# A change to a kernel

A Trainium2 kernel in raw Bass. Each change is traced through the code before it is run; then its result is given, and at the end why.

## The inputs

From the reference program:

~~~python
D_MODEL = 2048
BATCH = 1
SEQ = 256
DEPTH = 1
CHUNK = 64
N_META = 16
LEFT_PAD = CHUNK - N_META
Q_BLOCK = 128
MLA_HEADS = 16
Q_LORA = 512
KV_LORA = 512
QK_NOPE = 128
QK_ROPE = 64
V_HEAD = 128
MLA_WIDTH = MLA_HEADS * V_HEAD
MLA_SCALE = (QK_NOPE + QK_ROPE) ** -0.5
RET_HEADS = 8
RET_DK = 256
RET_DV = 256
RET_WIDTH = RET_HEADS * RET_DV
ROPE_BASE = 10000.0
IN_SIZES = (Q_LORA, KV_LORA, QK_ROPE, RET_HEADS * RET_DK, RET_HEADS * RET_DK, RET_WIDTH, RET_WIDTH, D_MODEL, D_MODEL)
IN_WIDTH = sum(IN_SIZES)
N_GROUPS = 4
EXPERTS_PER_GROUP = 8
N_EXPERTS = N_GROUPS * EXPERTS_PER_GROUP
TOP_K = 2
D_FF_EXPERT = 512
MOE_BLOCK = 128
ALPHA = (2.0 * DEPTH) ** 0.25
BETA = (8.0 * DEPTH) ** -0.25
LN_EPS = 1e-5
kernel_name = 'hybrid_mla_retention_hmoe_deepnorm'
_drawn_inputs = setup_inputs
def setup_inputs(seed: int = 0) -> dict:
    key = jax.random.key(seed)
    ks = jax.random.split(key, 24)
    f32 = jnp.float32
    def nrm(k, shape, scale):
        return jax.random.normal(k, shape, f32) * scale
    return {
        'x': nrm(ks[0], (BATCH, SEQ, D_MODEL), 1.0),
        'meta': nrm(ks[1], (N_META, D_MODEL), 1.0),
        'ln_in_g': 1.0 + nrm(ks[2], (D_MODEL,), 0.02),
        'ln_in_b': nrm(ks[3], (D_MODEL,), 0.02),
        'w_in': nrm(ks[4], (DEPTH, D_MODEL, IN_WIDTH), D_MODEL ** -0.5),
        'w_uq': nrm(ks[5], (DEPTH, Q_LORA, MLA_HEADS * (QK_NOPE + QK_ROPE)), Q_LORA ** -0.5),
        'w_ukv': nrm(ks[6], (DEPTH, KV_LORA, MLA_HEADS * (QK_NOPE + V_HEAD)), KV_LORA ** -0.5),
        'cq_g': 1.0 + nrm(ks[7], (DEPTH, Q_LORA), 0.02),
        'ckv_g': 1.0 + nrm(ks[8], (DEPTH, KV_LORA), 0.02),
        'ret_gn_g': 1.0 + nrm(ks[9], (DEPTH, RET_WIDTH), 0.02),
        'w_pa': nrm(ks[10], (DEPTH, MLA_WIDTH, D_MODEL), BETA * MLA_WIDTH ** -0.5),
        'w_pb': nrm(ks[11], (DEPTH, RET_WIDTH, D_MODEL), BETA * RET_WIDTH ** -0.5),
        'w_out': nrm(ks[12], (DEPTH, D_MODEL, D_MODEL), BETA * D_MODEL ** -0.5),
        'ln1_g': 1.0 + nrm(ks[13], (DEPTH, D_MODEL), 0.02),
        'ln1_b': nrm(ks[14], (DEPTH, D_MODEL), 0.02),
        'w_group': nrm(ks[15], (DEPTH, D_MODEL, N_GROUPS), D_MODEL ** -0.5),
        'b_group': nrm(ks[16], (DEPTH, N_GROUPS), 0.01),
        'w_expert': nrm(ks[17], (DEPTH, D_MODEL, N_EXPERTS), D_MODEL ** -0.5),
        'b_expert': nrm(ks[18], (DEPTH, N_EXPERTS), 0.01),
        'w1': nrm(ks[19], (DEPTH, N_EXPERTS, D_MODEL, D_FF_EXPERT), D_MODEL ** -0.5),
        'w3': nrm(ks[20], (DEPTH, N_EXPERTS, D_MODEL, D_FF_EXPERT), D_MODEL ** -0.5),
        'w2': nrm(ks[21], (DEPTH, N_EXPERTS, D_FF_EXPERT, D_MODEL), BETA * D_FF_EXPERT ** -0.5),
        'ln2_g': 1.0 + nrm(ks[22], (DEPTH, D_MODEL), 0.02),
        'ln2_b': nrm(ks[23], (DEPTH, D_MODEL), 0.02),
    }
def setup_inputs(seed=0):
    import zlib
    import numpy as np
    out = dict(_drawn_inputs(seed))
    spreads = {}
    factors = {'w_uq': 2.671,
     'cq_g': 8.0,
     'ckv_g': 8.0,
     'ret_gn_g': 32.166,
     'b_expert': 16.603,
     'ln2_g': 22.495,
     'ln2_b': 22.981,
     'b_group': 40.806}
    for name, (base, spread) in spreads.items():
        noise = np.random.default_rng([zlib.crc32(name.encode()), seed]).standard_normal(out[name].shape)
        drawn = base * np.exp(spread * noise) if base else spread * noise
        out[name] = __import__('jax').numpy.asarray(drawn.astype(out[name].dtype))
    for name, factor in factors.items():
        out[name] = (out[name] * factor).astype(out[name].dtype)
    return out
~~~

## The kernel

This version passes the check below. Parts that the changes do not touch are left out, as marked.

~~~python
from contextlib import ExitStack
import concourse.bass as bass
from concourse import mybir
F32 = mybir.dt.float32
F32R = mybir.dt.float32r
I32 = mybir.dt.int32
U32 = mybir.dt.uint32
ALU = mybir.AluOpType
ACT = mybir.ActivationFunctionType
AXX = mybir.AxisListType.X
P = 128
D_MODEL = 2048
KD = D_MODEL // P
N_META = 16
SEQ = 256
TT = SEQ // P
LT = N_META + SEQ
X0, X1 = N_META, N_META + P
EPS = 1e-5
ALPHA = 2.0 ** 0.25
H_MLA, NOPE, ROPE, VH = 16, 128, 64, 128
RANK = 512
KR = RANK // P
MLA_SCALE = (NOPE + ROPE) ** -0.5
MLA_PAIRS = H_MLA // 2
H_RET, DK = 8, 256
RET_PAIRS = H_RET // 2
C_CQ, C_CKV, C_KR = 0, 512, 1024
LAT_BANK, SS_BANK = (0, 4), (6, 5)
C_RQ = C_KR + ROPE
C_RK, C_RV, C_RG = C_RQ + 2048, C_RQ + 4096, C_RQ + 6144
C_GA, C_GB = C_RQ + 8192, C_RQ + 10240
N_GROUPS, PER_GROUP = 4, 8
N_EXP = N_GROUPS * PER_GROUP
FF = 512
KF = FF // P
SLOTS = 64
ROUNDS = SEQ // SLOTS
U = 2048
RING1 = 4
RING2 = 8
HELD = 4
N_CKV = 0
N_CQ = N_CKV + 4
N_KR = N_CQ + 4
N_KV = N_KR + 1
N_Q = N_KV + MLA_PAIRS
N_GA = N_Q + MLA_PAIRS
N_PA = N_GA + 16
N_RET = N_PA + 16
N_GB = N_RET + 16 * RET_PAIRS
N_OUT = N_GB + 32
N_UNITS = N_OUT + 16
def need(eng, sem, value):
    if not isinstance(value, int) or value > 0:
        eng.wait_ge(sem, value)
class Chain:
    def __init__(self, eng, sem):
        self.eng, self.sem, self.count, self.shift = eng, sem, 0, 0
    def after(self, ins):
        ins.then_inc(self.sem, 1)
        self.count += 1
        self.eng.wait_ge(self.sem, self.count + self.shift)
    def enter(self, per, turn):
        self.start, self.per, self.shift = self.count, per, per * turn
    def leave(self, turns):
        assert self.count - self.start == self.per, (self.count - self.start, self.per)
        self.count, self.shift = self.start + self.per * turns, 0
def moe_trunk(nc, ins, out):
# ... lines 70 to 72 left out
    def place(name, shape, at, dtype=F32):
        size = 4
        for s in shape[1:]:
            size *= s
        assert base + at + size <= end, (name, base + at + size, end)
        return nc.alloc_sbuf_tensor_at(name, shape, dtype, offset=base + at)
    def sem(name):
        return ctx.enter_context(nc.semaphore(name))
    with ctx:
# ... lines 82 to 157 left out
        ps = ctx.enter_context(nc.psum_tensor("ps", [P, 8, 512], F32))
# ... lines 159 to 216 left out
        def rows(w, u, c0, width=512):
            return w[512 * u:512 * (u + 1), bass.ds(c0, width)].rearrange("(k p) n -> p k n", p=P)
        def unit_view(t, slot, width=512):
            return t[:, slot, 0:4 * width].rearrange("p (k n) -> p k n", k=4)
        CONSTS = [(ident[:, :], ins["ident"]), (lng[:, :], ins["ln_in_g"]),
# ... lines 222 to 226 left out
        N_CONST = len(CONSTS)
        XR = (10, 22)
        X_SPLIT = [sum(y not in XR for y in range(x)) for x in range(25)]
        PAIRS = N_EXP // 2
        SCRATCH_ROWS = 2 * SEQ
        OUTSIDE = 4 * SCRATCH_ROWS
# ... lines 233 to 278 left out
        before = place("before", [P, P], K0 + 3072)
# ... lines 280 to 288 left out
        yscr = nc.dram_tensor("yscr", (SCRATCH_ROWS, D_MODEL), F32).ap()
# ... lines 290 to 336 left out
        def split_units(turn, x):
            return (24 - len(XR)) * (turn + x // 24) + X_SPLIT[x % 24]
        def slot2(x):
            return (x + 4) % RING2
        def landed2(turn, x):
            return 16 * (24 // RING2 * turn + (x + 4) // RING2 + (slot2(x) >= 4))
        def done(eng, turn, x):
            eng.wait_ge(s_used2, 24 * turn + x + 1)
        def body(first):
            return [*range(4), *range(4, 20)] if first else [*range(-4, 20)]
        def step(x, first):
            return x if first and x < 4 else x + 4
        G_AT = (4, 6, 8, 10, 16, 18, 20, 22)
        G_FIRST = (8, 9, 10, 11, 16, 18, 20, 22)
# ... lines 351 to 364 left out
            def up(turn, x, w, e):
                v = w[bass.ds(e, 1), :, :].rearrange("a (p k) n -> p (a k) n", p=P)
                for u in range(4):
                    load(turn, x + u, v[:, 4 * u:4 * u + 4, :])
            def down(turn, x, e):
                for c in range(KF):
                    load(turn, x + c, w2[bass.ds(e, 1), P * c:P * (c + 1), :].rearrange("a p n -> p (a n)"))
            def pair(turn, p, first=False):
                up(turn, 0 if first else -4, w1, 2 * p)
                if not first:
                    down(turn, 0, 2 * p - 1)
                up(turn, 4, w3, 2 * p)
                up(turn, 8, w1, 2 * p + 1)
                down(turn, 12, 2 * p)
                up(turn, 16, w3, 2 * p + 1)
            def one_round(turn):
                pair(turn, 0, first=True)
                with sp.Fori(1, PAIRS) as p:
                    pair(turn + p, p)
                down(turn + PAIRS - 1, 20, N_EXP - 1)
# ... lines 385 to 419 left out
            def scatter(filled, par):
                pool.wait_ge(s_h1, TT)
                pool.wait_ge(s_ye[par], filled)
                pool.indirect_dma_start(yscr[:, :], bass.IndirectOffsetOnAxis(dest[0:SLOTS, par:par + 1], 0),
                                        yall[0:SLOTS, par, :], None, bounds_check=SCRATCH_ROWS - 1,
                                        oob_is_err=False).then_inc(s_scat[par], 16)
            def pairs(first, end):
                with pool.Fori(first, end) as p:
                    scatter(p, 0)
                    scatter(p, 1)
# ... lines 430 to 438 left out
            def hi(turn, x):
                if x % 24 in XR:
                    return
                act.wait_ge(s_raw2[slot2(x)], landed2(turn, x))
                if isinstance(turn, int) and 24 * turn + x < HELD:
                    act.wait_ge(s_wused, N_UNITS)
                else:
                    done(act, turn, x - HELD)
                nc.scalar.activation(wh2[:, x % HELD, :], raw2[:, slot2(x), :], ACT.Copy).then_inc(s_wh2, 1)
            def gathered(g, par, q):
                act.wait_ge(s_gt, 8 * g + q + 1)
                nc.scalar.activation(xg[:, par, 2 * q:2 * q + 2, :, :],
                                     ps[:, 7 - q % 2, :].rearrange("p (k a c) -> p k a c", k=2, a=2),
                                     ACT.Copy).then_inc(s_xg, 1)
            def copy_up(turn, x, j, v):
                done(act, turn, x)
                need(act, s_hm, j)
                nc.scalar.activation(ab[:, v, :], ps[:, v, :], ACT.Copy).then_inc((s_ac, s_bc)[v], 1)
            def sigmoid(j):
                act.wait_ge(s_hm, j + 1)
                nc.scalar.activation(sg[:, :], ps[:, 6, 0:4 * SLOTS], ACT.Sigmoid).then_inc(s_sg, 1)
            def outputs(turn, x, j, par, before_):
                done(act, turn, x)
                need(act, s_scat[par], 16 * before_)
                nc.scalar.activation(yall[0:SLOTS, par, :].rearrange("p (b c) -> p b c", b=4), ps[0:SLOTS, 2:6, :],
                                     ACT.Copy, scale=wsc[0:SLOTS, par:par + 1]).then_inc(s_yc, 1)
            def pair(turn, par, first=False, early=None):
                for x in body(first):
                    k = step(x, first)
                    if k == 2 and early:
                        early()
                    if k == 11:
                        copy_up(turn, x, 2 * turn, 1)
                    if k == 23:
                        copy_up(turn, x, 2 * turn + 1, 1)
                    hi(turn, x + HELD)
                    if k == 0 and not first:
                        sigmoid(2 * turn - 1)
                    if k == 3:
                        copy_up(turn, x, 2 * turn, 0)
                    if k == 7 and not first:
                        outputs(turn, x, 2 * turn - 1, 1, turn - 1)
                    if k == 12:
                        sigmoid(2 * turn)
                    if k == 15:
                        copy_up(turn, x, 2 * turn + 1, 0)
                    if k == 19:
                        outputs(turn, x, 2 * turn, 0, turn)
                    for q in range(8):
                        if k == (G_FIRST if first else G_AT)[q]:
                            gathered(turn + 1, 1 - par, q)
            def one_round(turn, early=None):
                if not early:
                    for x in range(HELD):
                        hi(turn, x)
                pair(turn, 0, first=True, early=early)
                pair(turn + 1, 1)
                with act.Fori(1, PAIRS // 2) as i:
                    pair(turn + 2 * i, 0)
                    pair(turn + 2 * i + 1, 1)
                last = turn + PAIRS - 1
                sigmoid(2 * last + 1)
                outputs(last, 23, 2 * last + 1, 1, last)
            def weights_exp():
                for n in range(2):
                    act.wait_ge(s_r1, n + 1)
                    dst = eg if n == 0 else ex
                    nc.scalar.activation(dst[:, :, :], dst[:, :, :], ACT.Exp).then_inc(s_r2, 1)
            turned(3)
            hi(0, 0)
            hi(0, 1)
            for t in range(TT):
                act.wait_ge(s_h1, t + 1)
                nc.scalar.activation(xh1[:, t, :, :], mrg[:, t, :].rearrange("q (p k) -> q k p", k=KD),
                                     ACT.Copy).then_inc(s_xh1, 1)
            for u in range(4):
                gathered(0, 0, 2 * u)
                gathered(0, 0, 2 * u + 1)
                if u < 2:
                    hi(0, 2 + u)
            one_round(0, early=weights_exp)
            act.wait_ge(s_nx, 1)
            more = act.value_load(nxi[0:1, 0:1], min_val=0, max_val=ROUNDS - 1)
            with act.If(more > 0):
                with act.Fori(0, more) as r:
                    one_round(PAIRS * (r + 1))
        def vector_experts(dve, own):
            for t in range(TT):
                s = nc.vector.bn_aggr(mv[:, t, :], bst[:, t, :, :].rearrange("p a b -> p (a b)"))
            own.after(s)
            nc.vector.tensor_scalar_add(var[:, 0:2], mv[:, 0:2, 1], EPS).then_inc(s_var, 1)
            own.after(nc.vector.tensor_scalar_mul(negmu[:, :], mv[:, 0:2, 0], -1.0))
            dve.wait_ge(s_yt, 4)
            for t in range(TT):
                s = nc.vector.scalar_tensor_tensor(mrg[:, t, :], mrg[:, t, :], negmu[:, t:t + 1], ln1g[:, :],
                                                   ALU.add, ALU.mult)
            own.after(s)
            dve.wait_ge(s_rstd, 2 * RET_PAIRS + 4)
            def stream(t):
                nc.vector.scalar_tensor_tensor(mrg[:, t, :], mrg[:, t, :], rstd[:, t:t + 1], ln1b[:, :], ALU.mult,
                                               ALU.add).then_inc(s_h1, 1)
            def stream_rest(t):
                dve.wait_ge(s_xh1, t + 1)
                nc.vector.tensor_tensor(xl1[:, t, :, :], mrg[:, t, :].rearrange("q (p k) -> q k p", k=KD),
                                        xh1[:, t, :, :].bitcast(F32), ALU.subtract).then_inc(s_xl1, 1)
            def lo(turn, x):
                if x % 24 in XR:
                    return
                dve.wait_ge(s_wh2, split_units(turn, x) + 1)
                nc.vector.tensor_tensor(wl2[:, slot2(x), :], raw2[:, slot2(x), :], wh2[:, x % HELD, :].bitcast(F32),
                                        ALU.subtract).then_inc(s_wl2, 1)
            def b3(v, n):
                return v.unsqueeze(2).broadcast_to([P, TT, n])
            def first_max(values, n, oh, tmp, top):
                own.after(nc.vector.tensor_reduce(top, values, AXX, ALU.max))
                own.after(nc.vector.tensor_tensor(tmp, values, b3(top, n), ALU.is_ge))
                own.after(nc.vector.scalar_tensor_tensor(tmp, tmp, -64.0, order[:, 0:n].unsqueeze(1).broadcast_to([P, TT, n]),
                                                         ALU.mult, ALU.add))
                own.after(nc.vector.tensor_reduce(top, tmp, AXX, ALU.min))
                own.after(nc.vector.tensor_tensor(oh, tmp, b3(top, n), ALU.is_equal))
            G, E = N_GROUPS, N_EXP
            dve.wait_ge(s_lg, 1)
            for t in range(TT):
                s = nc.vector.scalar_tensor_tensor(lraw[:, t, :], wsumb[:, 0, :], negmu[:, t:t + 1],
                                                   ps[:, t, 0:G + E], ALU.mult, ALU.add)
            own.after(s)
            for t in range(TT):
                s = nc.vector.scalar_tensor_tensor(lg[:, t, :], lraw[:, t, :], rstd[:, t:t + 1], wsumb[:, 1, :],
                                                   ALU.mult, ALU.add)
            own.after(s)
            gl, el = lg[:, :, 0:G], lg[:, :, G:G + E]
            own.after(nc.vector.tensor_tensor(r1[:, :, 0:G], gl, brt[:, 0:G].unsqueeze(1).broadcast_to([P, TT, G]), ALU.add))
            first_max(r1[:, :, 0:G], G, ohg[:, :, :], r2[:, :, 0:G], rs[:, 0:2])
            own.after(nc.vector.tensor_scalar(gmask[:, :, :], ohg[:, :, :], -1.0, 1e30, ALU.add, ALU.mult))
            own.after(nc.vector.tensor_tensor(r1[:, :, :], el, brt[:, G:G + E].unsqueeze(1).broadcast_to([P, TT, E]), ALU.add))
            r14 = r1[:, :, :].rearrange("p t (g e) -> p t g e", g=G)
            own.after(nc.vector.tensor_tensor(r14, r14, gmask[:, :, :].unsqueeze(3).broadcast_to([P, TT, G, PER_GROUP]), ALU.add))
            first_max(r1[:, :, :], E, oh1[:, :, :], r2[:, :, :], rs[:, 8:10])
            own.after(nc.vector.scalar_tensor_tensor(r1[:, :, :], oh1[:, :, :], -4e30, r1[:, :, :], ALU.mult, ALU.add))
            first_max(r1[:, :, :], E, oh2[:, :, :], r2[:, :, :], rs[:, 8:10])
            nc.vector.tensor_tensor(asg[:, :, :], oh1[:, :, :], oh2[:, :, :], ALU.add).then_inc(s_asg, 1)
            dve.wait_ge(s_asg, 1)
            stream(0)
            own.after(nc.vector.tensor_scalar(r1[:, :, :], asg[:, :, :], -1000.0, 1000.0, ALU.mult, ALU.add))
            dve.wait_ge(s_rank, 1)
            pr = ps[:, 6:8, 0:E]
            own.after(nc.vector.tensor_tensor(rk_[:, :, 0:E], pr, r1[:, :, :], ALU.add))
            own.after(nc.vector.tensor_scalar_add(rk_[:, :, E:E + 2], rk_[:, :, 0:2], -float(SLOTS)))
            def gather_matrix(g, col):
                need(dve, s_gt, 8 * g)
                slots = slots2[:, :].rearrange("p (a s) -> p a s", a=2).unsqueeze(1).broadcast_to([P, TT, 2, SLOTS])
                ranks = rk_[:, :, bass.ds(col, 2)].unsqueeze(3).broadcast_to([P, TT, 2, SLOTS])
                nc.vector.tensor_tensor(pg[:, :, :].rearrange("p t (a s) -> p t a s", a=2), slots, ranks,
                                        ALU.is_equal).then_inc(s_pg, 1)
            gather_matrix(0, 0)
            own.after(nc.vector.scalar_tensor_tensor(r2[:, :, :], pr, 1.0, asg[:, :, :], ALU.add, ALU.mult))
            nc.vector.tensor_reduce(rs[:, 18:19], r2[:, :, :].rearrange("p t e -> p (t e)"), AXX, ALU.max).then_inc(s_mxr, 1)
            stream(1)
            for t in range(TT):
                stream_rest(t)
            for x in range(HELD):
                lo(0, x)
            def combine_weights():
                own.after(nc.vector.tensor_reduce(rs[:, 2:4], gl, AXX, ALU.max))
                nc.vector.tensor_tensor(eg[:, :, :], gl, b3(rs[:, 2:4], G), ALU.subtract).then_inc(s_r1, 1)
                dve.wait_ge(s_mxr, 1)
                for k, oh in enumerate((oh1, oh2)):
                    own.after(nc.vector.tensor_tensor(r2[:, :, :], oh[:, :, :], el, ALU.mult))
                    own.after(nc.vector.tensor_reduce(rs[:, 10 + 2 * k:12 + 2 * k], r2[:, :, :], AXX, ALU.add))
                own.after(nc.vector.tensor_tensor(rs[:, 14:16], rs[:, 10:12], rs[:, 12:14], ALU.max))
                nc.vector.tensor_tensor(ex[:, :, 0], rs[:, 10:12], rs[:, 14:16], ALU.subtract)
                nc.vector.tensor_tensor(ex[:, :, 1], rs[:, 12:14], rs[:, 14:16], ALU.subtract).then_inc(s_r1, 1)
                dve.wait_ge(s_mxt, 1)
                own.after(nc.vector.tensor_reduce(nxf[:, 0:1], ps[0:1, 5, 0:P], AXX, ALU.max))
                own.after(nc.vector.tensor_scalar(nxf[:, 1:2], nxf[:, 0:1], float(SLOTS), None, ALU.is_gt))
                own.after(nc.vector.scalar_tensor_tensor(nxf[:, 2:3], nxf[:, 0:1], float(2 * SLOTS), nxf[:, 1:2], ALU.is_gt, ALU.add))
                own.after(nc.vector.scalar_tensor_tensor(nxf[:, 3:4], nxf[:, 0:1], float(3 * SLOTS), nxf[:, 2:3], ALU.is_gt, ALU.add))
                nc.vector.tensor_copy(nxi[:, 0:1], nxf[:, 3:4]).then_inc(s_nx, 1)
                dve.wait_ge(s_r2, 2)
                own.after(nc.vector.tensor_reduce(rs[:, 4:6], eg[:, :, :], AXX, ALU.add))
                own.after(nc.vector.tensor_tensor(r2[:, :, 0:G], eg[:, :, :], ohg[:, :, :], ALU.mult))
                own.after(nc.vector.tensor_reduce(rs[:, 6:8], r2[:, :, 0:G], AXX, ALU.add))
                own.after(nc.vector.reciprocal(rs[:, 4:6], rs[:, 4:6]))
                own.after(nc.vector.tensor_tensor(rs[:, 6:8], rs[:, 6:8], rs[:, 4:6], ALU.mult))
                own.after(nc.vector.tensor_tensor(rs[:, 16:18], ex[:, :, 0], ex[:, :, 1], ALU.add))
                own.after(nc.vector.reciprocal(rs[:, 16:18], rs[:, 16:18]))
                own.after(nc.vector.tensor_tensor(rs[:, 16:18], rs[:, 16:18], rs[:, 6:8], ALU.mult))
                own.after(nc.vector.tensor_tensor(ex[:, :, :], ex[:, :, :], b3(rs[:, 16:18], 2), ALU.mult))
                own.after(nc.vector.tensor_tensor(wt[:, :, :], oh1[:, :, :], ex[:, :, 0:1].broadcast_to([P, TT, E]), ALU.mult))
                own.after(nc.vector.tensor_tensor(r2[:, :, :], oh2[:, :, :], ex[:, :, 1:2].broadcast_to([P, TT, E]), ALU.mult))
                own.after(nc.vector.tensor_tensor(wd[:, :, :, 0], wt[:, :, :], r2[:, :, :], ALU.add))
                dve.wait_ge(s_tok, 1)
                own.after(nc.vector.scalar_tensor_tensor(wd[:, :, :, 1], oh2[:, :, :], float(SEQ),
                                                         tokm[:, :].unsqueeze(2).broadcast_to([P, TT, E]),
                                                         ALU.mult, ALU.add))
                own.after(nc.vector.memset(beyond[:, :], float(OUTSIDE)))
            def select(turn, p):
                need(dve, s_hm, 2 * turn)
                slots = slots2[:, :].unsqueeze(1).unsqueeze(1).broadcast_to([P, TT, 2, 2 * SLOTS])
                ranks = rk_[:, :, bass.ds(2 * p, 2)].unsqueeze(3).broadcast_to([P, TT, 2, 2 * SLOTS])
                nc.vector.tensor_tensor(pd[:, :, :, :], slots, ranks, ALU.is_equal)
                nc.vector.tensor_copy(wdc[:, :, :, :], wd[:, :, bass.ds(2 * p, 2), :]).then_inc(s_pd, 1)
            def hidden(j, par, before_):
                dve.wait_ge(s_sg, j + 1)
                a = ps[:, 6, 0:4 * SLOTS].rearrange("p (f s) -> p f s", f=KF)
                b = ps[:, 6, 4 * SLOTS:8 * SLOTS].rearrange("p (f s) -> p f s", f=KF)
                nc.vector.tensor_tensor(hv[:, :, :], a, sg[:, :].rearrange("p (f s) -> p f s", f=KF),
                                        ALU.mult).then_inc(s_ha, 1)
                need(dve, s_scat[par], 16 * before_)
                nc.vector.tensor_copy(wsc[:, par:par + 1], ps[:, 7, 0:1])
                nc.vector.tensor_tensor(dest[:, par:par + 1], ps[:, 7, 1:2], beyond[:, :], ALU.add)
                dve.wait_ge(s_ha, j + 1)
                nc.vector.tensor_tensor(hv[:, :, :], hv[:, :, :], b, ALU.mult).then_inc(s_hp, 1)
                dve.wait_ge(s_hp, j + 1)
                nc.vector.tensor_scalar_mul(hx[:, :, 0:SLOTS], hv[:, :, :], 1.0).then_inc(s_hxh, 1)
                dve.wait_ge(s_hxh, j + 1)
                nc.vector.tensor_tensor(hx[:, :, SLOTS:2 * SLOTS], hv[:, :, :], hx[:, :, 0:SLOTS].bitcast(F32),
                                        ALU.subtract).then_inc(s_hxl, 1)
            def output_rest(j, par):
                dve.wait_ge(s_yc, j + 1)
                y = yall[0:SLOTS, par, :].rearrange("p (b c) -> p b c", b=4)
                nc.vector.scalar_tensor_tensor(y, ps[SLOTS:P, 2:6, :], wsc[SLOTS:P, par:par + 1], y, ALU.mult,
                                               ALU.add).then_inc(s_ye[par], 1)
            def pair(turn, p, first=False, early=None):
                for x in body(first):
                    k = step(x, first)
                    lo(turn, x + HELD)
                    if k == 1 and early:
                        early()
                    if k == 3 and first:
                        gather_matrix(turn + 1, 2 * p + 2)
                    if k == 0 and not first:
                        hidden(2 * turn - 1, 1, turn - 1)
                    if k == 1 and not first:
                        gather_matrix(turn + 1, 2 * p + 2)
                    if k == 7 and not first:
                        output_rest(2 * turn - 1, 1)
                    if k == 9:
                        select(turn, p)
                    if k == 12:
                        hidden(2 * turn, 0, turn)
                    if k == 19:
                        output_rest(2 * turn, 0)
            def one_round(turn, early=None):
                if not early:
                    for x in range(HELD):
                        lo(turn, x)
                pair(turn, 0, first=True, early=early)
                with dve.Fori(1, PAIRS) as p:
                    pair(turn + p, p)
                last = turn + PAIRS - 1
                hidden(2 * last + 1, 1, last)
                output_rest(2 * last + 1, 1)
            one_round(0, early=combine_weights)
            dve.wait_ge(s_nx, 1)
            more = dve.value_load(nxi[0:1, 0:1], min_val=0, max_val=ROUNDS - 1)
            with dve.If(more > 0):
                with dve.Fori(0, more) as r:
                    nc.vector.tensor_scalar_add(rk_[:, :, :], rk_[:, :, :], -float(SLOTS)).then_inc(s_next, 1)
                    dve.wait_ge(s_next, r + 1)
                    one_round(PAIRS * (r + 1))
            fin = Chain(dve, s_l2)
            for t in range(TT):
                s = nc.vector.tensor_tensor(acc[:, t, :].rearrange("q (p k) -> q k p", k=KD), xh1[:, t, :, :].bitcast(F32),
                                            xl1[:, t, :, :].bitcast(F32), ALU.add)
            fin.after(s)
            for t in range(TT):
                for r in range(2):
                    dve.wait_ge(s_y[2 * t + r], 16)
                    if r == 0:
                        s = nc.vector.scalar_tensor_tensor(acc[:, t, :], acc[:, t, :], ALPHA, yrow[:, t, r, :],
                                                           ALU.mult, ALU.add)
                    else:
                        s = nc.vector.tensor_tensor(acc[:, t, :], acc[:, t, :], yrow[:, t, r, :], ALU.add)
                    fin.after(s)
                for c in range(4):
                    s = nc.vector.bn_stats(bst[:, t, c, :], acc[:, t, 512 * c:512 * (c + 1)])
                fin.after(s)
                fin.after(nc.vector.bn_aggr(mv[:, t, :], bst[:, t, :, :].rearrange("p a b -> p (a b)")))
                nc.vector.tensor_scalar_add(var[:, t:t + 1], mv[:, t, 1:2], EPS).then_inc(s_var, 1)
            dve.wait_ge(s_ln2, 32)
            for t in range(TT):
                dve.wait_ge(s_rstd, 2 * RET_PAIRS + 5 + t)
                fin.after(nc.vector.tensor_scalar(acc[:, t, :], acc[:, t, :], mv[:, t, 0:1], rstd[:, t:t + 1],
                                                  ALU.subtract, ALU.mult))
                fin.after(nc.vector.tensor_tensor(acc[:, t, :], acc[:, t, :], ln2g[:, :], ALU.mult))
                nc.vector.tensor_tensor(acc[:, t, :], acc[:, t, :], ln2b[:, :], ALU.add).then_inc(s_fin, 1)
        def tensor_experts(pe, turn_stream, logits):
            turn_stream(3)
            logits(3)
            pe.wait_ge(s_asg, 1)
            nc.tensor.matmul(ps[:, 6, 0:N_EXP], before[:, :], asg[:, 0, :], start=True, stop=True)
            nc.tensor.matmul(ps[:, 7, 0:N_EXP], ones[:, :], asg[:, 0, :], start=True, stop=False)
            nc.tensor.matmul(ps[:, 7, 0:N_EXP], before[:, :], asg[:, 1, :], start=False, stop=True).then_inc(s_rank, 1)
            def gather(g, q, *waits):
                pe.wait_ge(s_pg, g + 1)
                for s, v in waits:
                    need(pe, s, v)
                need(pe, s_xg, 8 * g + max(q - 1, 0))
                bank = ps[:, 7 - q % 2, :].rearrange("p (k a h s) -> p k a h s", k=2, a=2, h=2)
                for b in range(2):
                    for h, src in enumerate((xh1, xl1)):
                        for t in range(TT):
                            m = nc.tensor.matmul(bank[:, b, :, h, :], src[:, t, 2 * q + b, :],
                                                 pg[:, t, :].rearrange("p (a s) -> p a s", a=2),
                                                 start=t == 0, stop=t == 1, skip_group_check=True)
                m.then_inc(s_gt, 1)
            def unit(turn, x, pairs_, start, stop):
                raw = x % 24 in XR
                if raw:
                    pe.wait_ge(s_raw2[slot2(x)], landed2(turn, x))
                else:
                    pe.wait_ge(s_wl2, split_units(turn, x) + 1)
                one = len({id(a[0]) for a in pairs_}) == 1
                for i, (o, s, c) in enumerate(pairs_):
                    st, sp_ = (start and (i == 0 or not one)), (stop and (i == 3 or not one))
                    if raw:
                        m = nc.tensor.matmul(o, s.bitcast(F32), raw2[:, slot2(x), c:c + 512], start=st, stop=sp_,
                                             skip_group_check=True)
                    else:
                        nc.tensor.matmul(o, s, wh2[:, x % HELD, c:c + 512], start=st, stop=False, skip_group_check=True)
                        m = nc.tensor.matmul(o, s, wl2[:, slot2(x), c:c + 512], start=False, stop=sp_,
                                             skip_group_check=True)
                m.then_inc(s_used2, 1)
            def up(turn, x, u, v, par, a):
                o = ps[:, v, :]
                unit(turn, x, [(o, xg[:, par, 4 * u + k, a, :], 512 * k) for k in range(4)], u == 0, u == 3)
            def down(turn, x, c):
                unit(turn, x, [(ps[:, 2 + nb, :], hx[:, c, :], 512 * nb) for nb in range(4)], c == 0, c == 3)
            def mix(turn, j, a, *waits):
                pe.wait_ge(s_ac, j + 1)
                pe.wait_ge(s_bc, j + 1)
                pe.wait_ge(s_pd, turn + 1)
                for s, v in waits:
                    need(pe, s, v)
                for v in range(2):
                    for f in range(KF):
                        c = SLOTS * (4 * v + f)
                        nc.tensor.matmul(ps[:, 6, c:c + SLOTS], ab[:, v, P * f:P * (f + 1)], fold[:, :],
                                         start=True, stop=True, skip_group_check=True)
                for t in range(TT):
                    m = nc.tensor.matmul(ps[:, 7, 0:2], pd[:, t, a, :], wdc[:, t, a, :], start=t == 0, stop=t == 1,
                                         skip_group_check=True)
                m.then_inc(s_hm, 1)
            def pair(turn, par, first=False, early=False):
                for x in body(first):
                    k = step(x, first)
                    j = 2 * turn
                    if early and k < 4:
                        gather(0, 2 * k)
                        gather(0, 2 * k + 1)
                        pe.wait_ge(s_xg, 2 * k + 2)
                    elif k == 0:
                        pe.wait_ge(s_xg, 8 * turn + 8)
                    if k == 0:
                        need(pe, s_ac, j)
                    if early and k == 8:
                        pe.wait_ge(s_mxr, 1)
                        nc.tensor.transpose(ps[0:1, 5, 0:P], rs[:, 18:19], ident[:, :]).then_inc(s_mxt, 1)
                    if k == 16 and early:
                        pe.wait_ge(s_nx, 1)
                    if k == 4:
                        pe.wait_ge(s_hxl, j)
                        pe.wait_ge(s_ye[0], turn)
                    if k == 8:
                        need(pe, s_bc, j)
                    if k == 12:
                        pe.wait_ge(s_ac, j + 1)
                    if k == 16:
                        pe.wait_ge(s_hxl, j + 1)
                        need(pe, s_ye[1], turn)
                    if k == 20:
                        pe.wait_ge(s_bc, j + 1)
                    u = k % 4
                    if k < 4:
                        up(turn, x, u, 0, par, 0)
                    elif k < 8 or 16 <= k < 20:
                        down(turn, x, u)
                    elif k < 12:
                        up(turn, x, u, 1, par, 0)
                    elif k < 16:
                        up(turn, x, u, 0, par, 1)
                    else:
                        up(turn, x, u, 1, par, 1)
                    if k == 0 and not first:
                        mix(turn - 1, j - 1, 1)
                    if k == 12:
                        mix(turn, j, 0, (s_xg, 8 * (turn + 1) + 4))
                    for q in range(8):
                        if k == (G_FIRST if first else G_AT)[q]:
                            gather(turn + 1, q, *([(s_hp, j if q < 2 else j + 1)] if q in (0, 1, 4, 5) else []))
            def one_round(turn, early=False):
                pair(turn, 0, first=True, early=early)
                pair(turn + 1, 1)
                with pe.Fori(1, PAIRS // 2) as i:
                    pair(turn + 2 * i, 0)
                    pair(turn + 2 * i + 1, 1)
                last = turn + PAIRS - 1
                j = 2 * last + 1
                mix(last, j, 1, (s_xg, 8 * (last + 2)))
                pe.wait_ge(s_hxl, j + 1)
                pe.wait_ge(s_ye[0], last + 1)
                for c in range(KF):
                    down(last, 20 + c, c)
                pe.wait_ge(s_ye[1], last + 1)
            pe.wait_ge(s_xl1, TT)
            one_round(0, early=True)
            more = pe.value_load(nxi[0:1, 0:1], min_val=0, max_val=ROUNDS - 1)
            with pe.If(more > 0):
                with pe.Fori(0, more) as r:
                    one_round(PAIRS * (r + 1))
        block = ctx.enter_context(nc.Block())
        def unit_width(n):
            return 384 if N_Q <= n < N_GA else 512
        def more_loads(n):
            split = {N_KR: 1, **{N_Q + g: 2 for g in range(MLA_PAIRS)}}
            return sum(m for x, m in split.items() if x <= n and x % RING1 == n % RING1)
        @block.sync
        def _(sp):
            def load(n, turn, dst, src):
                need(sp, s_wused, n - RING1 + 1 + 4 * turn if n >= RING1 or not isinstance(turn, int) or turn else 0)
                sp.dma_start(dst, src).then_inc(s_raw[n % RING1], 16)
            def job(n, turn, w, c0):
                for u in range(4):
                    load(n + u, turn, unit_view(raw1, (n + u) % RING1), rows(w, u, c0))
            sp.dma_start(xme[:, :], ins["meta"]).then_inc(s_x[TT], 16)
            for t in range(TT):
                sp.dma_start(xin[:, t, :], ins["x"][0, P * t:P * (t + 1), :]).then_inc(s_x[t], 16)
            job(N_CKV, 0, w_in, C_CKV)
            job(N_CQ, 0, w_in, C_CQ)
            need(sp, s_wused, N_KR - RING1 + 1)
            kr_dst = raw1[:, N_KR % RING1, :].rearrange("p (k n) -> p k n", k=KD)
            kr_src = w_in[:, C_KR:C_KR + ROPE].rearrange("(k p) n -> p k n", p=P)
            sp.dma_start(kr_dst[:, :, 0:ROPE], kr_src).then_inc(s_raw[N_KR % RING1], 16)
            sp.dma_start(kr_dst[:, :, ROPE:2 * ROPE], kr_src).then_inc(s_raw[N_KR % RING1], 16)
            for g in range(MLA_PAIRS):
                load(N_KV + g, 0, unit_view(raw1, (N_KV + g) % RING1), rows(w_ukv, 0, 512 * g))
            for g in range(MLA_PAIRS):
                n = N_Q + g
# ... lines 878 to 901 left out
            def hi(n, turn=0):
                landed = 16 * (n // RING1 + 1 + turn + more_loads(n))
                act.wait_ge(s_raw[n % RING1], landed)
                need(act, s_wused, n - RING1 + 1 + 4 * turn if n >= RING1 else 0)
                c = 4 * unit_width(n)
                nc.scalar.activation(wh[:, n % RING1, 0:c], raw1[:, n % RING1, 0:c], ACT.Copy).then_inc(s_wh, 1)
            def affine(b):
                act.wait_ge(s_tr, b + 1)
                need(act, s_hl, b - 3)
                nc.scalar.activation(ht_tmp[:, b % 4, :], ps[:, b % 4, 0:LT], ACT.Identity, bias=lnb[:, b:b + 1],
                                     scale=lng[:, b:b + 1]).then_inc(s_hv, 1)
            def latents(j, last):
                act.wait_ge(s_wused, last + 1)
                b = LAT_BANK[j]
                nc.scalar.activation(clat[:, j, :, :], ps[:, b:b + 4, 0:LT], ACT.Copy)
                nc.scalar.activation(csq[:, j, :, :], ps[:, b:b + 4, 0:LT], ACT.Square).then_inc(s_lat, 1)
            def root(j, count):
                act.wait_ge(s_sv, count)
                nc.scalar.activation(crs[:, j, :], crs[:, j, :], ACT.Sqrt).then_inc(s_sq, 1)
            def latent_hi(j, count):
                act.wait_ge(s_cn, KR * count)
                nc.scalar.activation((cqh, ckh)[j][:, :, :], csq[:, j, :, :], ACT.Copy).then_inc(s_ch, 1)
            def key_copy(g):
                act.wait_ge(s_wused, N_KV + g + 1)
                b = 4 * (g % 2)
                nc.scalar.activation(kn[:, 2 * g:2 * g + 2, :], ps[:, b:b + 2, 0:LT], ACT.Copy).then_inc(s_kc, 1)
            def query_copy(g):
                act.wait_ge(s_wused, N_Q + g + 1)
                b = 2 * (g % 4)
                nc.scalar.activation(qro[:, 2 * g + 1, :], ps[:, b + 1, 0:SEQ], ACT.Copy).then_inc(s_qc, 1)
                nc.scalar.activation(qn[:, 2 * g:2 * g + 2, :], ps[:, b, :].rearrange("p (a q) -> p a q", a=2),
                                     ACT.Copy).then_inc(s_qc, 1)
            def softmax(h):
                act.wait_ge(s_mx, h + 1)
                need(act, s_pt, h - 1)
                for t, (c0, c1) in enumerate(((0, KT0), (KT0, KT0 + KT1))):
                    e = nc.scalar.activation(prob[:, h % 2, c0:c1], ps[:, 4 + h % 2, c0:c1], ACT.Exp,
                                             bias=amax[:, h % 2, t:t + 1], scale=MLA_SCALE,
                                             accum_out=asum[:, h % 2, t:t + 1])
                e.then_inc(s_ex, 1)
            def transposed(h):
                act.wait_ge(s_pt, h + 1)
                need(act, s_pv, h - 1)
                nc.scalar.activation(pt[:, h % 2, :], ps[:, 4 + h % 2, 0:3 * P], ACT.Copy)
                nc.scalar.activation(ptm[:, h % 2, :], ps[0:N_META, 6 + h % 2, SEQ:2 * SEQ],
                                     ACT.Copy).then_inc(s_ptc, 1)
            def sigmoid_a(c):
                act.wait_ge(s_wused, N_GA + 4 * (c + 1))
                b = 2 * (c % 2)
                nc.scalar.activation(mrg[:, :, 512 * c:512 * (c + 1)], ps[:, b:b + 2, :], ACT.Sigmoid).then_inc(s_g, 1)
# ... lines 952 to 995 left out
            def values(g, x):
                act.wait_ge(s_task, 10 * g + x + 1)
                if x < 2:
                    nc.scalar.activation(vn[:, x, :], ps[:, 6 + x, :], ACT.Copy).then_inc(s_vn, 1)
                else:
                    nc.scalar.activation(vnm[:, :], ps[0:N_META, 6, :], ACT.Copy).then_inc(s_vn, 1)
            def ret_gate(g):
                act.wait_ge(s_wused, N_RET + 16 * (g + 1))
                nc.scalar.activation(sil[:, :, :], ps[:, 0:2, :], ACT.Sigmoid).then_inc(s_sig, 1)
# ... lines 1005 to 1034 left out
            def turned(j):
                act.wait_ge(s_yt, j + 1)
                nc.scalar.activation(yt[:, 4 * j:4 * j + 4, :],
                                     ps[:, 2 * j:2 * j + 2, :].rearrange("p b (k q) -> p (b k) q", k=2),
                                     ACT.Copy).then_inc(s_ytc, 1)
# ... lines 1040 to 1046 left out
        def _(dve):
            own = Chain(dve, s_dve)
            def lo(n, turn=0):
                dve.wait_ge(s_wh, n + 1 + 4 * turn)
                c = 4 * unit_width(n)
                nc.vector.tensor_tensor(wl[:, n % RING1, 0:c], raw1[:, n % RING1, 0:c],
                                        wh[:, n % RING1, 0:c].bitcast(F32), ALU.subtract).then_inc(s_wl, 1)
# ... lines 1054 to 1058 left out
            def moments(t, r, x):
                dve.wait_ge(s_x[t], 16)
                for c in range(4):
                    s = nc.vector.bn_stats(bst[0:r, t, c, :], x[:, 512 * c:512 * (c + 1)])
                own.after(s)
                own.after(nc.vector.bn_aggr(mv[0:r, t, :], bst[0:r, t, :, :].rearrange("p a b -> p (a b)")))
                nc.vector.tensor_scalar_add(var[0:r, t:t + 1], mv[0:r, t, 1:2], EPS).then_inc(s_var, 1)
            def normalise(i, t, r, x):
                dve.wait_ge(s_rstd, i + 1)
                nc.vector.tensor_scalar(x, x, mv[0:r, t, 0:1], rstd[0:r, t:t + 1], ALU.subtract,
                                        ALU.mult).then_inc(s_xn, 1)
# ... lines 1070 to 1075 left out
            def split_input(b):
                dve.wait_ge(s_hv, b + 1)
                nc.vector.tensor_scalar_mul(hth[:, b, :], ht_tmp[:, b % 4, :], 1.0).then_inc(s_hh, 1)
                dve.wait_ge(s_hh, b + 1)
                nc.vector.tensor_tensor(htl[:, b, :], ht_tmp[:, b % 4, :], hth[:, b, :].bitcast(F32),
                                        ALU.subtract).then_inc(s_hl, 1)
# ... lines 1082 to 1085 left out
            def mean_square(j, count):
                dve.wait_ge(s_ss, count)
                nc.vector.tensor_scalar(crs[:, j, :], ps[:, SS_BANK[j], 0:LT], 1.0 / RANK, EPS, ALU.mult,
                                        ALU.add).then_inc(s_sv, 1)
            def scale_latents(j, count):
                dve.wait_ge(s_sq, count)
                own.after(nc.vector.reciprocal(crs[:, j, :], crs[:, j, :]))
                for b in range(KR):
                    nc.vector.scalar_tensor_tensor(csq[:, j, b, :], clat[:, j, b, :], cg[:, j, b:b + 1],
                                                   crs[:, j, :], ALU.mult, ALU.mult).then_inc(s_cn, 1)
            def latent_lo(j, count):
                dve.wait_ge(s_ch, count)
                h, l = ((cqh, cql), (ckh, ckl))[j]
                nc.vector.tensor_tensor(l[:, :, :], csq[:, j, :, :], h[:, :, :].bitcast(F32),
                                        ALU.subtract).then_inc(s_cl, 1)
            def rotary_key():
                dve.wait_ge(s_krot, 1)
                own.after(nc.vector.tensor_tensor(krt2[:, :], ps[:, 7, 0:LT], sin_a[:, :], ALU.mult))
                own.after(nc.vector.tensor_tensor(krt[:, :], krt[:, :], cos_a[:, :], ALU.mult))
                nc.vector.tensor_tensor(kr[:, :], krt[:, :], krt2[:, :], ALU.add).then_inc(s_kr, 1)
            def value_copy(g):
                dve.wait_ge(s_wused, N_KV + g + 1)
                b, c = 4 * (g % 2), 2 * VH * g
                nc.vector.tensor_copy(vx[:, :, c:c + 2 * VH], ps[:, b + 2, :].rearrange("p (t c) -> p t c", t=TT))
                nc.vector.tensor_copy(vm[:, c:c + 2 * VH], ps[0:N_META, b + 3, 0:2 * VH]).then_inc(s_vc, 1)
            def rotary_queries(g):
                dve.wait_ge(s_rotd, g + 1)
                b = 2 * (g % 4) + 1
                raw, dst = qro[:, 2 * g + 1, :], qro[:, 2 * g, :]
                nc.vector.tensor_tensor(dst, ps[:, b, SEQ:2 * SEQ], sin_a[:, X0:LT], ALU.mult)
                own.after(nc.vector.tensor_tensor(raw, raw, cos_a[:, X0:LT], ALU.mult))
                nc.vector.tensor_tensor(dst, dst, raw, ALU.add).then_inc(s_qr, 1)
            def maxima(h):
                dve.wait_ge(s_sc, h + 1)
                need(dve, s_ex, h - 1)
                nc.vector.tensor_reduce(amax[:, h % 2, 0:1], ps[:, 4 + h % 2, 0:KT0], AXX, ALU.max)
                own.after(nc.vector.tensor_reduce(amax[:, h % 2, 1:2], ps[:, 4 + h % 2, KT0:KT0 + KT1], AXX, ALU.max))
                nc.vector.tensor_scalar_mul(amax[:, h % 2, :], amax[:, h % 2, :], -MLA_SCALE).then_inc(s_mx, 1)
            def probabilities(h):
                dve.wait_ge(s_ex, h + 1)
                own.after(nc.vector.reciprocal(asum[:, h % 2, :], asum[:, h % 2, :]))
                for t, (c0, c1) in enumerate(((0, KT0), (KT0, KT0 + KT1))):
                    s = nc.vector.tensor_scalar_mul(prob[:, h % 2, c0:c1], prob[:, h % 2, c0:c1],
                                                    asum[:, h % 2, t:t + 1])
                s.then_inc(s_pn, 1)
            def store_head(h):
                dve.wait_ge(s_pv, h + 1)
                src = ps[:, 6 + h % 2, 0:SEQ]
                own.after(nc.vector.tensor_scalar_mul(oth[:, h, :], src, 1.0))
                nc.vector.tensor_tensor(otl[:, h, :], src, oth[:, h, :].bitcast(F32), ALU.subtract).then_inc(s_oa, 1)
            def merge_a(c):
                dve.wait_ge(s_wused, N_PA + 4 * (c + 1))
                dve.wait_ge(s_g, c + 2)
                b, dst = 2 * (c % 2), mrg[:, :, 512 * c:512 * (c + 1)]
                nc.vector.tensor_tensor(dst, ps[:, b:b + 2, :], dst, ALU.mult).then_inc(s_m, 1)
# ... lines 1141 to 1181 left out
            def merge_b(turn):
                dve.wait_ge(s_wused, N_GB + 8 * (turn + 1))
                dst = mrg[:, :, bass.ds(512 * turn, 512)]
                own.after(nc.vector.tensor_tensor(gtmp[:, :, :], ps[:, 2:4, :], gate[:, :, :], ALU.mult))
                nc.vector.tensor_tensor(dst, dst, gtmp[:, :, :], ALU.add).then_inc(s_m, 1)
            def gates(turn, first=False):
                for k in range(8):
                    lo(N_GB + k + 2, 2 * turn)
                    for x in ((3,), (4, 5, 7), (8, 9), (11, 12))[k] if first and k < 4 else ():
                        ret_task(RET_PAIRS - 1, x)
                    if k == 7:
                        dve.wait_ge(s_g, 4 + turn + 2)
                        merge_b(turn)
# ... lines 1195 to 1248 left out
            def silu(g):
                dve.wait_ge(s_sig, g + 1)
                nc.vector.tensor_tensor(sil[:, :, :], sil[:, :, :], ps[:, 0:2, :], ALU.mult).then_inc(s_sil, 1)
# ... lines 1252 to 1294 left out
            def copy_out(j):
                dve.wait_ge(s_wused, N_OUT + 4 * (j + 1))
                for t in range(TT):
                    nc.vector.tensor_copy(mrg[:, t, 512 * j:512 * (j + 1)], ps[:, 2 * j + t, :]).then_inc(s_co, 1)
                for t in range(TT):
                    dve.wait_ge(s_co, 2 * j + t + 1)
                    s = nc.vector.bn_stats(bst[:, t, j, :], mrg[:, t, 512 * j:512 * (j + 1)])
                own.after(s)
            def router_sums():
                G = N_GROUPS + N_EXP
                dve.wait_ge(s_c2, 16 * 12)
                nc.vector.tensor_tensor(gwr[:, :, :], wr[:, :, :], g1t[:, :].unsqueeze(2).broadcast_to([P, KD, G]), ALU.mult)
                own.after(nc.vector.tensor_tensor(bwr[:, :, :], wr[:, :, :],
                                                  b1t[:, :].unsqueeze(2).broadcast_to([P, KD, G]), ALU.mult))
                nc.vector.tensor_reduce(wsum[:, 0, :], gwr[:, :, :].rearrange("p k n -> p n k"), AXX, ALU.add)
                nc.vector.tensor_reduce(wsum[:, 1, :], bwr[:, :, :].rearrange("p k n -> p n k"), AXX,
                                        ALU.add).then_inc(s_ws, 1)
# ... lines 1312 to 1328 left out
            def inverse_roots(count, c0, c1):
                pool.wait_ge(s_var, count)
                nc.gpsimd.tensor_tensor(rstd[:, c0:c1], var[:, c0:c1], half[:, c0:c1], ALU.pow).then_inc(s_rstd, 1)
# ... lines 1332 to 1369 left out
            def turn_input(b):
                need(pe, s_hv, b - 3)
                nc.tensor.transpose(ps[:, b % 4, 0:X0], xme[:, P * b:P * (b + 1)], ident[0:N_META, 0:N_META])
                for t in range(TT):
                    m = nc.tensor.transpose(ps[:, b % 4, X0 + P * t:X0 + P * (t + 1)],
                                            xin[:, t, P * b:P * (b + 1)], ident[:, :])
                m.then_inc(s_tr, 1)
            def square_sums(j, count):
                pe.wait_ge(s_lat, count)
                for b in range(KR):
                    m = nc.tensor.matmul(ps[:, SS_BANK[j], 0:LT], ones[:, :], csq[:, j, b, :],
                                         start=b == 0, stop=b == KR - 1)
                m.then_inc(s_ss, 1)
# ... lines 1383 to 1448 left out
            def rotate(g):
                pe.wait_ge(s_qc, 2 * g + 1)
                nc.tensor.matmul(ps[:, 2 * (g % 4) + 1, SEQ:2 * SEQ], rot[:, :], qro[:, 2 * g + 1, :], start=True,
                                 stop=True, skip_group_check=True).then_inc(s_rotd, 1)
# ... lines 1453 to 1528 left out
                def between(x):
                    if x < 13:
                        ret_task(RET_PAIRS - 1, x if x < 11 else 99)
                    else:
                        ret_task(RET_PAIRS - 1, x - 2)
# ... lines 1534 to 1566 left out
            def ret_meta_scores(g):
                pe.wait_ge(s_std, 3 * g + 1)
                for a in range(2):
                    for d in range(2):
                        m = nc.tensor.matmul(ps[0:N_META, 7, SEQ * a:SEQ * (a + 1)], rk[:, a, d, 0:X0],
                                             rq[:, a, d, :], start=d == 0, stop=d == 1, skip_group_check=True)
                m.then_inc(s_task, 1)
# ... lines 1574 to 1585 left out
            def turn_head(g, a):
                pe.wait_ge(s_on, 2 * g + a + 1)
                for c in range(2):
                    for t in range(TT):
                        m = nc.tensor.transpose(ps[:, 6 + a, SEQ * c + P * t:SEQ * c + P * (t + 1)],
                                                onat[:, a, t, P * c:P * (c + 1)], ident[:, :])
                m.then_inc(s_task, 1)
# ... lines 1593 to 1638 left out
            def turn_stream(j):
                pe.wait_ge(s_co, 2 * j + 2)
                for t in range(TT):
                    for b in range(4):
                        m = nc.tensor.transpose(ps[:, 2 * j + b // 2, SEQ * (b % 2) + P * t:SEQ * (b % 2) + P * (t + 1)],
                                                mrg[:, t, 512 * j + P * b:512 * j + P * (b + 1)], ident[:, :])
                m.then_inc(s_yt, 1)
            def logits(j):
                pe.wait_ge(s_ytc, j + 1)
                for t in range(TT):
                    for b in range(4 * j, 4 * j + 4):
                        m = nc.tensor.matmul(ps[:, t, 0:N_GROUPS + N_EXP], yt[:, b, P * t:P * (t + 1)], gwr[:, b, :],
                                             start=b == 0, stop=b == KD - 1, skip_group_check=True)
                if j == 3:
                    m.then_inc(s_lg, 1)
# ... lines 1654 to 1685 left out
_INS = ['x', 'meta', 'ln_in_g', 'ln_in_b', 'w_in', 'w_uq', 'w_ukv', 'cq_g', 'ckv_g', 'ret_gn_g', 'w_pa', 'w_pb',
        'w_out', 'ln1_g', 'ln1_b', 'w_group', 'b_group', 'w_expert', 'b_expert', 'w1', 'w3', 'w2', 'ln2_g', 'ln2_b']
def tables(np):
# ... lines 1689 to 1691 left out
    def angles(dim):
        inv = f(10000.0) ** (-np.arange(0, dim, 2, dtype=f) / f(dim))
        a = (pos[None, :] * inv.astype(f)[:, None]).astype(f)
        return np.cos(a.astype(np.float64)).astype(f), np.sin(a.astype(np.float64)).astype(f)
    c, s = angles(ROPE)
    out["cos_a"], out["sin_a"] = np.tile(c, (4, 1)), np.tile(s, (4, 1))
# ... lines 1698 to 1721 left out
    out["slots"] = np.tile(np.concatenate([slot, slot])[None], (P, 1))
    out["before"] = np.triu(np.ones((P, P), f), 1)
    out["order"] = np.tile(np.arange(N_EXP, dtype=f)[None], (P, 1))
    out["fold"] = np.concatenate([np.eye(SLOTS, dtype=f)] * 2, 0)
    return out
def kernel(**inputs):
# ... lines 1728 to 1737 left out
    for name, a in given.items():
        a = _np.ascontiguousarray(a)
        arrays[f"in_{name}_dram"] = a
        args[name] = nc.dram_tensor(f"in_{name}_dram", a.shape, _mybir.dt.from_np(a.dtype), kind="ExternalInput").ap()
    out = nc.dram_tensor("out_0_dram", (1, SEQ, D_MODEL), F32, kind="ExternalOutput").ap()
# ... lines 1743 to 1746 left out
~~~

## The check

Each version is built for the chip and then run in the instruction-level simulator with its race detector on. The run must end, and the outputs must be finite and agree with the reference within bounds. A version can fail by a data race, a semaphore race, a deadlock, NaN or inf, wrong values, a read of memory that it has not written, or a refusal by the build. The simulator fills memory that was never written with NaN and refuses most reads of bytes that still belong to an earlier tile.

## Change 1, to the kernel above

~~~diff
--- before.py
+++ after.py
@@ -662,6 +662,8 @@
             def pair(turn, p, first=False, early=None):
                 for x in body(first):
                     k = step(x, first)
+                    if k == (8 if first else 5):
+                        select(turn, p)
                     lo(turn, x + HELD)
                     if k == 1 and early:
                         early()
@@ -673,8 +675,6 @@
                         gather_matrix(turn + 1, 2 * p + 2)
                     if k == 7 and not first:
                         output_rest(2 * turn - 1, 1)
-                    if k == 9:
-                        select(turn, p)
                     if k == 12:
                         hidden(2 * turn, 0, turn)
                     if k == 19:
~~~

### Trace

1. Hunk 1 adds, in the Vector `pair`, `if k == (8 if first else 5): select(turn, p)` ahead of `lo(turn, x + HELD)`. Hunk 2 removes `if k == 9: select(turn, p)`, which came after `lo`, `early`, `hidden`, `gather_matrix` and `output_rest`. `select` waits on `s_hm`, reads `slots2`, `rk_` and `wd`, writes `pd` and `wdc`, and increments `s_pd`. No shape, bank or index changes.

2. Does it run exactly once per pair? With `first`, `body` gives x = 0..19 and `step` gives k = 0,1,2,3,8,9,...,23, so k = 8 occurs once, at x = 4. Otherwise x = -4..19 and k = 0..23, so k = 5 occurs once, at x = 1. Over 16 pairs per round there are 16 `s_pd` increments, as before. The different constants are needed because k = 5 never occurs in a first pair, and the code supplies k = 8 there.

3. Are the sources complete at turn 0? `early()` is `combine_weights` at k = 1. Both halves of `wd` are written under `own.after`, `wd[:, :, :, 0]` and then `wd[:, :, :, 1]`, so their completion is awaited before the call returns. `select(0, 0)` comes at k = 8, after k = 2 and k = 3. `rk_[:, :, 0:E]` and its two extra columns also end in `own.after`. The Trainium skill's VectorE page warns that a same-engine read after write needs a semaphore; these chains supply it.

4. Can the earlier write of `pd` or `wdc` hit an unfinished read? The only printed reader is `mix`, through `pd[:, t, a, :]` and `wdc[:, t, a, :]`, and its last matmul increments `s_hm`. For turn 1, old readers are `mix(0, 0, 0)`, which makes `s_hm` 1, and `mix(0, 1, 1)` at PE k = 0 of turn 1, which makes it 2. `need(dve, s_hm, 2 * turn)` waits for 2. For turn 7 the count is 14, after `mix(6, 13, 1)`. For turn 15 it is 30. The TensorE page states that matmuls complete in program order, so the last matmul's increment covers the others. The wait travels inside `select`, so the move does not lose it.

5. Can that wait, now four steps earlier, close a cycle? At Vector k = 0, `hidden(2 * turn - 1, ...)` already waits `s_sg >= 2 * turn`. ScalarE's `sigmoid(2 * turn - 1)` waits `s_hm >= 2 * turn` before that increment. Thus at k = 5 the threshold has already been met: for turn 1, `s_sg` 2 implies `s_hm` 2. The following `lo(turn, 5)` is not held up by anything new.

6. The first pair of a later round, turn 16: the previous round ends with `hidden(31, 1, 15)`, which waits `s_sg` 32 and so `s_hm` 32. `select(16, 0)` needs 32. The in-place subtraction on `rk_` is completed by `dve.wait_ge(s_next, r + 1)`. At turn 0 `need` gets zero and emits no wait; there is no earlier `mix`.

7. Could `mix` take the wrong turn's matrices because `s_pd` rises sooner? `mix(turn - 1, ..., 1)` needs `s_pd >= turn`. Raising it to turn + 1 requires `s_hm >= 2 * turn`, hence that mix is already finished. `mix(turn, j, 0)` at PE k = 12 needs turn + 1 and gets it earlier. All `s_pd` increments come from one queue, in order.

8. Does crossing other Vector work reorder a dependence? In steady pairs `select` now precedes `lo` at k = 5..9 and `output_rest` at k = 7; those touch `wl2`, `raw2`, `wh2`, `yall`, `wsc` and banks 2 to 5. `gather_matrix` at k = 1 remains ahead, only reads `rk_`, and writes `pg`. In the first pair only `lo(turn, 8)` and `lo(turn, 9)` are crossed. No printed access is shared with `pd` or `wdc`.

9. Those crossed `lo` calls indirectly awaited used units: `hi(0, 8)` waits `s_used2` 5 and `hi(0, 9)` waits 6. Would that order have protected `pd`? The printed units read `xg`, weights and `hx`, not `pd`. The placement lines of `pd` and `wdc` are left out, so an overlap cannot be checked and none is assumed.

10. Operands, dtypes and the slice `bass.ds(2 * p, 2)` are unchanged; at p = 15 it takes experts 30 and 31. The riskiest access is the early `pd` overwrite, closed by `need(dve, s_hm, 2 * turn)`, whose count is already implied by the preceding `hidden`. Values are the same. The forecast is a pass.

Verdict before the run: it passes the check (chance of passing: 95 in 100).

### Result

The version passed the check. It also gave the right result on a Trainium2 chip.

## Why change 1 passed

A near version deadlocked:

~~~text
DeadlockException: Deadlock detected!
simulate(): machine quiescent with 18 timeline(s) still parked — deadlock:
  core 0 I-10638: parked on SemWait { wait: SyncWait { sync_type: semaphore, id: 193, ant_name: Some("s_pd"), wait_mode: sem_ge_imm, wait_value: Some(1), wait_reg: None }, receive_overhead_ns: 12 }
  core 0 I-2004: parked on SemWait { wait: SyncWait { sync_type: semaphore, id: 194, ant_name: Some("s_hm"), wait_mode: sem_ge_imm, wait_value: Some(1), wait_reg: None }, receive_overhead_ns: 8 }
[cut]
~~~

From that version to this one:

~~~diff
--- before.py
+++ after.py
@@ -663,5 +663,5 @@
                 for x in body(first):
                     k = step(x, first)
-                    if k == 5:
+                    if k == (8 if first else 5):
                         select(turn, p)
                     lo(turn, x + HELD)
~~~

The place that could break most easily is the first pair. There `body(True)` with `step` gives k = 0 to 3 and then 8 to 23, so k = 5 never occurs. `if k == (8 if first else 5):` gives that pair its one `select`, at x = 4.

In the near version `if k == 5:` skips it. PE at k = 12 runs `mix(0, 0, 0)`, whose `pe.wait_ge(s_pd, turn + 1)` needs 1, and only `select` increments `s_pd`. That is the message's parked wait on `s_pd` for 1. `mix` therefore never increments `s_hm`, and a second instruction is parked on `s_hm` for 1; it is likely ScalarE's `sigmoid(0)`, with `act.wait_ge(s_hm, j + 1)`. Vector then likely stops in `hidden(0, 0, 0)` on `s_sg`, so it never reaches the next pair's `select`.

In steady pairs the early overwrite of `pd` and `wdc` is held by `need(dve, s_hm, 2 * turn)`. `hidden(2 * turn - 1, ...)` at k = 0 already implies that count through `s_sg`, so the earlier wait adds no cycle. The deciding rule comes from the code: each turn needs one `s_pd` increment before its own `mix`.

The trace in hindsight. The forecast was right. Step 2 decided it: it listed the k values of a first pair, found k = 5 missing, and showed that the constant 8 supplies the call. That is exactly what separates this version from the one that deadlocked. Steps 4 and 5 closed the overwrite and the earlier wait, with counts 2, 14 and 30 that recount correctly. Step 9 rested on left-out placement lines and said so; the simulator pass shows no fault from them there, and the correct result on the chip agrees.

To carry over. When a call guarded by a step number moves within a loop whose first trip skips some steps, list the step values of every variant. Check that each turn still issues the call once, before the wait that consumes its increment.
